# A change to a kernel

A Trainium2 kernel in Tile. Each change is traced through the code before it is run; then its result is given, and at the end why.

## The inputs

From the reference program:

~~~python
D_MODEL = 1024
BATCH = 1
SEQ = 512
DEPTH = 2
RET_HEADS = 4
RET_DK = 128
RET_DV = 128
RET_CHUNK = 128
ROPE_BASE = 10000.0
GDN_HEADS = 4
GDN_DK = 128
GDN_DV = 128
GDN_CHUNK = 64
SHORT_CONV = 4
RET_WIDTH = RET_HEADS * RET_DV
GDN_WIDTH = GDN_HEADS * GDN_DV
MIX0_OUT = RET_WIDTH + GDN_WIDTH
MIX0_SPLITS = (RET_HEADS * RET_DK, RET_HEADS * RET_DK, RET_WIDTH, RET_WIDTH,
               GDN_HEADS * GDN_DK, GDN_HEADS * GDN_DK, GDN_WIDTH, GDN_WIDTH,
               GDN_HEADS, GDN_HEADS)
MIX0_IN = sum(MIX0_SPLITS)
D_RNN = D_MODEL
LRU_BLOCKS = 8
LRU_BLOCK = D_RNN // LRU_BLOCKS
LRU_CONV = 4
LRU_C = 8.0
D_FF = ((8 * D_MODEL // 3 + 127) // 128) * 128
FFN_CONV = 3
EPS = 1e-6
N_EVEN = (DEPTH + 1) // 2
N_ODD = DEPTH // 2
HEAD_DIM = 64
BLK = 128
GRID_W = 64
WIN_HEADS = 4
WIN_KV_HEADS = 2
WINDOW = 128
MLA_HEADS = 4
MLA_Q_RANK = 256
MLA_KV_RANK = 128
MLA_NOPE = 64
MLA_ROPE = 32
MLA_V = 64
AX_HEADS = 4
AX_KV_HEADS = 2
DIFF_HEADS = 4
DIFF_QK = 32
DIFF_V = 64
def setup_inputs(seed=0):
    out = dict(first_inputs(seed))
    for name, value in second_inputs(seed + 1).items():
        if name != "x":
            out[name + "_2"] = value
    return out
def setup_inputs(seed=0):
    import zlib
    import numpy as np
    out = dict(_drawn_inputs(seed))
    spreads = {}
    factors = {'norm_ffn': 2.779,
     'gdn_out_gain': 5.445,
     'lru_b_a': 8.0,
     'lru_b_x': 8.0,
     'ffn_conv_b': 5.039,
     'norm_final': 2.689,
     'win_sink_2': 8.0,
     'mla_q_norm_2': 8.0,
     'mla_kv_norm_2': 8.0,
     'ax_q_norm_2': 8.0,
     'ax_k_norm_2': 8.0,
     'diff_lambda_2': 2.762,
     'diff_subln_2': 8.0}
    for name, (base, spread) in spreads.items():
        noise = np.random.default_rng([zlib.crc32(name.encode()), seed]).standard_normal(out[name].shape)
        drawn = base * np.exp(spread * noise) if base else spread * noise
        out[name] = __import__('jax').numpy.asarray(drawn.astype(out[name].dtype))
    for name, factor in factors.items():
        out[name] = (out[name] * factor).astype(out[name].dtype)
    return out
~~~

## The kernel

This version passes the check below. Parts that the changes do not touch are left out, as marked.

~~~python
import math
from contextlib import ExitStack, contextmanager, nullcontext
from itertools import cycle
import numpy as np
import concourse.bass as bass
import concourse.tile as tile
from concourse import mybir
F32 = mybir.dt.float32
F32R = mybir.dt.float32r
AF = mybir.ActivationFunctionType
ALU = mybir.AluOpType
AX = mybir.AxisListType
PSUM = bass.MemoryType.PSUM
P = 128
T = 512
D = 1024
KC = D // P
HALVES = (slice(0, T // 2), slice(T // 2, T))
NB = T // P
DFF = 2816
FC = DFF // P
HF = FC // 2
EPS1 = 1e-6
EPS2 = 1e-5
ALPHA = 4.0 ** 0.25
NEG = -1e30
SLOPES = [2.0 ** -(k + 1.0) for k in range(8)]
class Packer:
    def __init__(self):
        self.parts, self.at, self.n = [], {}, 0
    def add(self, name, a):
        a = np.asarray(a, np.float32).reshape(P, -1)
        self.at[name] = (self.n, a.shape[1])
        self.parts.append(a)
        self.n += a.shape[1]
    def array(self):
        return np.ascontiguousarray(np.concatenate(self.parts, axis=1))
def base_consts():
    c = Packer()
    p = np.arange(P)
    c.add("ident", np.eye(P))
    c.add("blk64", (p[:, None] // 64 == p[None, :] // 64))
    c.add("half2", p[:, None] // 64 == np.arange(2)[None, :])
    return c
def gdn_consts():
    c = Packer()
    p = np.arange(P)
    j = np.arange(64)
    c.add("tri", (p[:, None] // 64 == p[None, :] // 64) & (p[:, None] <= p[None, :]))
    c.add("e2", p[:, None] % 64 == j[None, :])
    c.add("mls", np.where(j[None, :] < p[:, None] % 64, 0.0, NEG))
    c.add("mu", np.where(j[None, :] >= p[:, None] % 64, 0.0, NEG))
    c.add("hsel", p[:, None] // 64 == np.arange(2)[None, :])
    return c
def ret_consts():
    c = Packer()
    p = np.arange(P)
    t = np.arange(T)
    half = 64
    inv = (10000.0 ** (-np.arange(half, dtype=np.float32) / np.float32(half))).astype(np.float32)
    ang = t.astype(np.float32)[None, :] * inv[:, None]
    cos, sin = np.cos(ang), np.sin(ang)
    c.add("cos", np.concatenate([cos, cos]))
    c.add("sin", np.concatenate([sin, -sin]))
    return c
def ret_decays():
    lg = np.log1p(-np.exp2(-5.0 - np.arange(4)))[:, None, None]
    rel = (np.arange(T)[None, :] - np.arange(P)[:, None])[None]
    return (np.where(rel >= 0, np.exp(lg * np.maximum(rel, 0)), 0.0) * 128.0**-0.5).astype(np.float32)
def rope_tables(pos, dim):
    inv = (10000.0 ** (-np.arange(0, dim, 2, dtype=np.float32) / np.float32(dim))).astype(np.float32)
    ang = np.asarray(pos, np.float32)[:, None] * inv[None, :]
    return np.cos(ang), np.sin(ang)
# ... lines 74 to 113 left out
def units_ft(w):
    k, n = w.shape
    return np.ascontiguousarray(w.reshape(k // P, P, n // P, P).transpose(2, 1, 0, 3)).reshape(n // P, P, k)
def units_tf(w, kper):
    k, n = w.shape
    u = k // (P * kper)
    return np.ascontiguousarray(w.reshape(u, kper, P, n).transpose(0, 2, 1, 3)).reshape(u, P, kper * n)
def cols(v):
    return np.ascontiguousarray(v.reshape(-1, P).T)
def rep(v):
    return np.repeat(np.asarray(v).reshape(1, -1), P, axis=0)
# ... lines 125 to 154 left out
HP = [0, 2, 1, 3]
# ... lines 156 to 180 left out
        def heads(m, n):
            return [m[:, 64 * k : 64 * k + 64] for k in range(n)]
# ... lines 183 to 211 left out
        def rows(m):
            return [m[64 * h : 64 * h + 64] for h in HP]
# ... lines 214 to 220 left out
            x[c, :, 16 * c + j, j] = 1.0
    o["cx"] = x.reshape(P, 512)
    o["cr"] = ret_consts().array()
    o["cd"] = ret_decays()
    o["ca"] = att_consts().array()
    return o
class Meta(dict):
    pass
def vec_index():
    shapes = {
        "norm_mix": (2, D), "norm_ffn": (2, D), "ffn_conv_w": (2, 3, 2 * DFF), "ffn_conv_b": (2, 2 * DFF),
        "ln_g_2": (2, 3, D), "ln_b_2": (2, 3, D), "mla_q_norm_2": (2, 256), "mla_kv_norm_2": (2, 128),
        "win_sink_2": (2, 4), "ax_q_norm_2": (2, 64), "ax_k_norm_2": (2, 64), "diff_lambda_2": (2, 4, 32),
        "diff_subln_2": (2, 64), "gdn_conv_w": (1, 4, 1536), "lru_conv_w": (1, 4, D), "lru_conv_b": (1, D),
        "lru_b_a": (1, D), "lru_b_x": (1, D), "lru_lambda": (1, D), "gdn_out_gain": (1, 128),
        "norm_final": (D,), "gdn_a_log": (1, 4), "gdn_dt_bias": (1, 4),
    }
    return pack_vecs({k: np.zeros(v, np.float32) for k, v in shapes.items()})
class Prog:
    def __init__(self, tc, I, ctx):
        self.tc, self.nc, self.I = tc, tc.nc, I
        nc = self.nc
        self.uid = 0
        self.open = []
        self.main = ctx.enter_context(tc.tile_pool(name="main", bufs=1))
        self.psa = ctx.enter_context(tc.tile_pool(name="psa", bufs=1, space=PSUM))
        vi = vec_index()
        self.vi = vi.at
        self.vecs = self.main.tile([P, vi.n], F32, tag="vecs", name="vecs")
        cb = base_consts()
        cbt = self.main.tile([P, cb.n], F32, tag="cb", name="cbt")
        self.ident = self.sl(cbt, cb, "ident")
        self.blk64 = self.sl(cbt, cb, "blk64")
        self.half2 = self.sl(cbt, cb, "half2")
        nc.sync.dma_start(self.vecs[:, :KC], I["vecs"][:, :KC])
        self.h = [self.main.tile([P, T], F32, tag="h", name=self.nm("h"), bufs=KC) for _ in range(KC)]
        nc.sync.dma_start(self.h[0], I["xT"][0:P, :])
        self.first = [self.weights(I["w0_ba"][0], KC)]
        for k in range(1, KC):
            nc.sync.dma_start(self.h[k], I["xT"][k * P : (k + 1) * P, :])
        self.first.append(self.weights(I["w0_gdn"][KC // 2], KC))
        nc.sync.dma_start(cbt, I["cb"])
        nc.sync.dma_start(self.vecs[:, KC:], I["vecs"][:, KC:])
        self.ones = self.main.tile([P, 1], F32, tag="ones", name="ones")
        nc.vector.memset(self.ones, 1.0)
        self.mean = self.main.tile([P, P], F32R, tag="mean", name="mean")
        self.mhalf = self.main.tile([P, 1], F32, tag="mhalf", name="mhalf")
        nc.vector.memset(self.mhalf, -0.5)
    def sl(self, t, pk, name):
        a, n = pk.at[name]
        return t[:, a : a + n]
    def v(self, name, c=None):
        a, n = self.vi[name]
        if c is None:
            return self.vecs[:, a : a + n]
        return self.vecs[:, a + c : a + c + 1]
    def nm(self, s):
        self.uid += 1
        return f"{s}_{self.uid}"
    @contextmanager
    def phase(self, name, psum, **bufs):
        with ExitStack() as ctx:
            self.pool = ctx.enter_context(self.tc.tile_pool(name=name, bufs=1, reuse_waits="tile"))
            self.bufs = bufs
            if psum is not None:
                self.psum, self.around = psum, None
                self.psp = ctx.enter_context(self.tc.tile_pool(name=name + "_ps", bufs=1, space=PSUM, reuse_waits="tile"))
            yield self.pool
    def share(self, ctx):
        self.psum = {"acc": 2, "s": 2, "t": 2, "o": 1}
        self.psp = ctx.enter_context(self.tc.tile_pool(name="ps", bufs=1, space=PSUM, reuse_waits="tile"))
    def t(self, s="t", dt=F32, tag="e"):
        return self.pool.tile([P, T], dt, tag=tag, name=self.nm(s), bufs=self.bufs[tag])
    def n(self, s="n"):
        return self.norms.tile([P, T], F32, tag="n", name=self.nm(s))
    def bct(self):
        return self.main.tile([P, T], F32, tag="bc", name=self.nm("bc"), bufs=2)
    def sm(self, n, s="sm", shape=None):
        return self.main.tile(list(shape or (P, n)), F32, tag="sm", name=self.nm(s), bufs=24)
    def acc(self):
        return self.pt(tag=next(self.around) if self.around else "acc")
    def stp(self):
        return self.psa.tile([P, T], F32, tag="st", name=self.nm("st"), bufs=1)
    def pt(self, shape=(P, T), tag="s"):
        return self.psp.tile(list(shape), F32, tag=tag, name=self.nm("ps" + tag), bufs=self.psum[tag])
    def load_const(self, pool, name, pk):
        t = pool.tile([P, pk.n], F32, tag="c_" + name, name="ct_" + name)
        self.nc.sync.dma_start(t, self.I[name])
        return t
    def load_split(self, src, n, pool=None):
        nc = self.nc
        raw = self.main.tile([P, 1024], F32, tag="wr", name=self.nm("wr"), bufs=3)
        if pool is None:
            hi = self.main.tile([P, 1024], F32R, tag="wh", name=self.nm("wh"), bufs=2)
            lo = self.main.tile([P, 1024], F32R, tag="wl", name=self.nm("wl"), bufs=2)
        else:
            hi = pool.tile([P, n], F32R, tag=self.nm("wh"), name=self.nm("wh"))
            lo = pool.tile([P, n], F32R, tag=self.nm("wl"), name=self.nm("wl"))
        nc.sync.dma_start(raw[:, :n], src)
        for a in range(0, n, 512):
            b = min(n, a + 512)
            nc.scalar.activation(hi[:, a:b], raw[:, a:b], AF.Copy)
            nc.vector.tensor_tensor(lo[:, a:b], raw[:, a:b], hi[:, a:b].bitcast(F32), op=ALU.subtract)
        return hi, lo
    def split(self, src, hi, lo):
        nc = self.nc
        nc.scalar.activation(hi, src, AF.Copy)
        nc.vector.tensor_tensor(lo, src, hi.bitcast(F32), op=ALU.subtract)
    def xpair(self, tag="x"):
        if tag == "x":
            return (
                self.main.tile([P, T], F32R, tag="x", name=self.nm("xh"), bufs=16),
                self.main.tile([P, T], F32R, tag="x", name=self.nm("xl"), bufs=16),
            )
        return self.t("ph", F32R, tag), self.t("pl", F32R, tag)
    def mm3(self, ps, wh, wl, xh, xl, start, stop):
        nc = self.nc
        nc.tensor.matmul(ps, wh, xh, start=start, stop=False)
        nc.tensor.matmul(ps, wh, xl, start=False, stop=False)
        nc.tensor.matmul(ps, wl, xh, start=False, stop=stop)
    def weights(self, src, nk, tag=None):
# ... lines 342 to 348 left out
        for k0 in range(0, nk, 8):
            n = min(8, nk - k0)
            raw = self.main.tile([P, 1024], F32, tag="wr", name=self.nm("wr"), bufs=3)
            nc.sync.dma_start(raw[:, : n * P], src[:, k0 * P : (k0 + n) * P])
            for j0 in range(0, n, 4):
                m = min(4, n - j0)
                hi, lo = self.xpair(tag)
                self.split(raw[:, j0 * P : (j0 + m) * P], hi[:, : m * P], lo[:, : m * P])
                out += [(hi[:, k * P : (k + 1) * P], lo[:, k * P : (k + 1) * P]) for k in range(m)]
        return out
    def mac(self, W, X, cols=slice(0, T), tag=None, off=None):
        ps = self.pt(tag=tag) if tag else self.acc()
        o = ps[:, : cols.stop - cols.start]
        if off is not None:
            self.nc.tensor.matmul(o, self.mean[:], off[:, cols], start=True, stop=False)
        for k, (wh, wl) in enumerate(W):
            self.mm3(o, wh, wl, X[k][0][:, cols], X[k][1][:, cols], k == 0 and off is None, k == len(W) - 1)
        return ps
    def proj(self, src, X, nk=KC):
        return self.mac(self.weights(src, nk), X)
    def chunks(self, srcs, X, evac, group, lag=0):
        W = [self.weights(srcs[i], KC, None if i < 2 else "m") for i in range(group)]
        for cols in HALVES:
            for i in range(group):
                evac(i, self.mac(W[i], X, cols), cols)
                next(self.tail, None)
        for i, ps in self.lagged(srcs[group:], X, lag):
            evac(group + i, ps, slice(0, T))
    def rsq(self, out, src, scale, eps):
        nc = self.nc
        nc.vector.tensor_scalar(out, src, scale, eps, op0=ALU.mult, op1=ALU.add)
        self.invroot(out)
    def invroot(self, t):
        self.nc.gpsimd.tensor_tensor(t, t, self.mhalf[:, 0:1].to_broadcast(list(t.shape)), op=ALU.pow)
    def tok_sums(self, sqs):
        ps = self.stp()
        for tb in range(NB):
            for j, sq in enumerate(sqs):
                self.nc.tensor.matmul(
                    ps[:, tb : tb + 1], sq[:, tb * P : (tb + 1) * P], self.ones[:, 0:1], start=j == 0, stop=j == len(sqs) - 1
                )
        return ps
    def spread(self, rs, ps=None):
        ps = ps or self.stp()
        for j in range(rs.shape[1]):
            self.nc.tensor.transpose(ps[:, j * P : (j + 1) * P], rs[:, j : j + 1].to_broadcast([P, P]), self.ident)
        return ps
    def bcast(self, rs):
        ps = self.spread(rs)
        bc = self.bct()
        self.nc.scalar.copy(bc[:], ps[:])
        return bc
    def rms_in(self, h, gain, first=False):
        nc = self.nc
        X, tot = [], self.bct()
        sqs = [tot] + [self.main.tile([P, T], F32, tag="x", name=self.nm("sq"), bufs=16) for _ in range(KC - 2)] + [self.bct()]
        for k in range(KC):
            hi, lo = self.xpair()
            sq = sqs[k]
            if first and k in (3, 5):
                nc.vector.tensor_tensor(sq[:], h[k][:], h[k][:], op=ALU.mult)
            elif k < KC - 1:
                nc.scalar.activation(sq[:], h[k][:], AF.Square)
            if 0 < k < KC - 1:
                nc.gpsimd.tensor_tensor(tot[:], tot[:], sq[:], op=ALU.add)
            g = self.v(gain, k)
            nc.scalar.activation(hi[:], h[k][:], AF.Copy, scale=g)
            nc.vector.scalar_tensor_tensor(
                out=lo[:], in0=h[k][:], scalar=g, in1=hi[:].bitcast(F32), op0=ALU.mult, op1=ALU.subtract
            )
            if k == KC - 1:
                nc.scalar.activation(sq[:], h[k][:], AF.Square)
            X.append((hi, lo))
        def scale():
            ps = self.tok_sums((tot, sq))
            rs = self.sm(NB, "rs")
            self.rsq(rs[:], ps[:, :NB], 1.0 / D, EPS1)
            return self.bcast(rs[:])
        return X, scale
    def lagged(self, srcs, X, lag):
        made = []
        for i, src in enumerate(srcs):
            made.append((i, self.proj(src, X)))
            if len(made) > lag:
                yield made.pop(0)
        yield from made
    def conv_ffn(self, h, l):
        nc, I = self.nc, self.I
        X, scale = self.rms_in(h, f"norm_ffn{l}")
        bc = None
        for half in range(2):
            mid, c = [], []
            chs = [part * FC + j for j in range(half * HF, half * HF + HF) for part in range(2)]
            for i, ps in self.lagged([I[f"wu{l}"][ch] for ch in chs], X, 2 if half == 0 else 0):
                ch = chs[i]
                bc = bc if bc is not None else scale()
                u = self.t("u")
                nc.vector.tensor_tensor(u[:], ps[:], bc[:], op=ALU.mult)
                e = self.t("cv")
                nc.scalar.activation(e[:], u[:], AF.Identity, bias=self.v(f"fcb{l}", ch), scale=self.v(f"fcw{l}2", ch))
                for s in (1, 2):
                    nc.vector.scalar_tensor_tensor(
                        out=e[:, s:], in0=u[:, : T - s], scalar=self.v(f"fcw{l}{2 - s}", ch), in1=e[:, s:],
                        op0=ALU.mult, op1=ALU.add,
                    )
# ... lines 454 to 458 left out
                nc.gpsimd.tensor_tensor(gate[:], gate[:], val[:], op=ALU.mult)
                hi, lo = self.xpair("m")
                self.split(gate[:], hi[:], lo[:])
                mid.append((hi, lo))
            for nb in range(KC):
                ps = self.proj(I[f"wd{l}"][nb][:, half * HF * P : (half + 1) * HF * P], mid, HF)
                nc.vector.tensor_tensor(h[nb][:], ps[:], h[nb][:], op=ALU.add)
    def conv4(self, u, pre, ch, bias=None):
        nc = self.nc
        e = self.t("cv")
        if bias is None:
            nc.scalar.activation(e[:], u[:], AF.Copy, scale=self.v(f"{pre}3", ch))
        else:
            nc.vector.tensor_scalar(e[:], u[:], self.v(f"{pre}3", ch), bias, op0=ALU.mult, op1=ALU.add)
        for s in (1, 2, 3):
            nc.vector.scalar_tensor_tensor(
                out=e[:, s:], in0=u[:, : T - s], scalar=self.v(f"{pre}{3 - s}", ch), in1=e[:, s:],
                op0=ALU.mult, op1=ALU.add,
            )
        return e
    def lru_mixer(self, h):
        with self.phase("lru", {"acc": 3, "s": 4}, e=10, q=2, r=16, g=8, a=8) as pool:
            return self.lru_body(h, pool)
    def lru_body(self, h, pool):
        nc, I = self.nc, self.I
        lam = self.v("llam")
        ab = self.sm(KC)
        nc.scalar.activation(ab[:], lam, AF.Abs)
        ex = self.sm(KC)
        nc.scalar.activation(ex[:], ab[:], AF.Exp, scale=-1.0)
        ln = self.sm(KC)
        nc.scalar.activation(ln[:], ex[:], AF.Ln, bias=self.ones[:, 0:1])
        mx = self.sm(KC)
        nc.vector.tensor_scalar(mx[:], lam, -1.0, 0.0, op0=ALU.mult, op1=ALU.max)
        cl = self.sm(KC, "cl")
        nc.vector.tensor_tensor(cl[:], mx[:], ln[:], op=ALU.add)
        nc.vector.tensor_scalar(cl[:], cl[:], -8.0, None, op0=ALU.mult)
        X, scale = self.rms_in(h, "norm_mix1")
        wah, wal = self.load_split(I["wl_a"][0], D, pool)
        wxh, wxl = self.load_split(I["wl_x"][0], D, pool)
        st, xs = [], []
        after = last = None
        def gates(n):
            nonlocal last
            xr, xh, xl = xs[n]
            s = slice(n * P, (n + 1) * P)
            pr = self.pt()
            self.mm3(pr[:], wah[:, s], wal[:, s], xh[:], xl[:], True, True)
            pi = self.pt()
            self.mm3(pi[:], wxh[:, s], wxl[:, s], xh[:], xl[:], True, True)
            r = self.t("r", tag="r")
            i = self.t("i", tag="r")
            with self.tc.issue_after(after) if after else nullcontext():
                nc.scalar.activation(r[:], pr[:], AF.Sigmoid, bias=self.v("lba", n))
                last = nc.scalar.activation(i[:], pi[:], AF.Sigmoid, bias=self.v("lbx", n)).ins
            nc.gpsimd.tensor_tensor(i[:], i[:], xr[:], op=ALU.mult)
            a = self.t("a", tag="a")
            st.append((a, r, i))
        def decay(n):
            nonlocal after
            with self.tc.issue_after(last):
                for m in range(n - 4, n):
                    a, r, i = st[m]
                    nc.scalar.activation(a[:], r[:], AF.Exp, scale=cl[:, m : m + 1])
                    after = nc.scalar.activation(r[:], r[:], AF.Tanh, scale=cl[:, m : m + 1]).ins
                    q = self.t("q", tag="q")
                    nc.gpsimd.tensor_tensor(q[:], a[:], a[:], op=ALU.mult)
                    nc.vector.scalar_tensor_tensor(out=r[:], in0=q[:], scalar=1.0, in1=r[:], op0=ALU.add, op1=ALU.mult)
        xp = self.lagged([I["wl_in"][KC + n] for n in range(KC)], X, 2)
        bc = None
        for n in range(KC + 1):
            if n < KC:
# ... lines 531 to 535 left out
                xh, xl = self.xpair("e")
                self.split(xr[:], xh[:], xl[:])
                xs.append((xr, xh, xl))
            if n > 0:
# ... lines 540 to 550 left out
        for n in range(KC):
            a, q, ix = st[n]
            with self.tc.issue_after(after):
                nc.scalar.activation(q[:], q[:], AF.Sqrt, scale=-1.0)
            nc.gpsimd.tensor_tensor(q[:], q[:], ix[:], op=ALU.mult)
            nc.vector.tensor_tensor_scan(ix[:], a[:], q[:], 0.0, ALU.mult, ALU.add)
        ys = []
        for n in range(KC):
# ... lines 559 to 561 left out
            hi, lo = self.xpair("r")
            self.split(g[:], hi[:], lo[:])
            ys.append((hi, lo))
        self.add_out(h, "wl_out", ys)
        return h
    def add_out(self, h, w, ys):
        for nb in range(KC):
            ps = self.proj(self.I[w][nb], ys)
            self.nc.vector.tensor_tensor(h[nb][:], ps[:], h[nb][:], op=ALU.add)
    def split_x(self, h):
        X = []
        for k in range(KC):
            hi, lo = self.xpair()
            self.split(h[k][:], hi[:], lo[:])
            X.append((hi, lo))
        return X
    def total(self, tot, new, eng):
        if tot is None:
            return new
        t = self.n("tot")
        eng.tensor_tensor(t[:], tot[:], new[:], op=ALU.add)
        return t
    def out_norm(self, x, src, Y, c, l, s, late=2, out=None):
        nc = self.nc
        E = KC - late
        nk = len(Y)
        def put(nb, ps, cols):
            xs = x[nb][:, cols]
            nc.vector.scalar_tensor_tensor(
                out=xs, in0=ps[:, : cols.stop - cols.start], scalar=c, in1=xs, op0=ALU.mult, op1=ALU.add
            )
        off = self.norms.tile([P, T], F32R, tag="n", name=self.nm("off"))
        if c * ALPHA == 0.5:
            nc.gpsimd.tensor_tensor(off[:], x[0][:], x[1][:], op=ALU.add)
        else:
            nc.scalar.copy(off[:], x[0][:])
        s1, s2 = None, None
        def square(k):
            nonlocal s2
            sq = self.n("sq")
            nc.scalar.activation(sq[:], x[k][:], AF.Square)
            if s2 is None:
                s2 = sq
            else:
                nc.gpsimd.tensor_tensor(s2[:], s2[:], sq[:], op=ALU.add)
        for nb in range(E):
            put(nb, self.mac(self.weights(src(nb), nk), Y, off=off), slice(0, T))
            square(nb)
            s1 = self.total(s1, x[nb], nc.gpsimd if self.around else nc.vector)
        W = [self.weights(src(nb), nk, "m") for nb in range(E, KC)]
        X = [] if out is not None else [self.xpair() for _ in range(KC)]
        def products(cols, tags):
            n = cols.stop - cols.start
            sh = s1[:, cols]
            for i, nb in enumerate(range(E, KC)):
                put(nb, self.mac(W[i], Y, cols, tags and tags[i % 2], off), cols)
                xs = x[nb][:, cols]
                sq = self.n("sq")
                nc.scalar.activation(sq[:, :n], xs, AF.Square)
                if nb < KC - 1:
                    new = self.n("s1")
                    nc.vector.tensor_tensor(new[:, :n], sh, xs, op=ALU.add)
                    sh = new[:, :n]
                    nc.vector.tensor_tensor(s2[:, cols], s2[:, cols], sq[:, :n], op=ALU.add)
            return (sh, xs), (s2[:, cols], sq[:, :n])
        def stats(cols, sums):
            tb = (cols.stop - cols.start) // P
            n = tb * P
            ps = self.stp()
            for g, parts in enumerate(sums):
                for j in range(tb):
                    for a, part in enumerate(parts):
# ... lines 634 to 636 left out
                        )
            m = self.sm(2 * tb, "m")
            nc.vector.tensor_scalar(m[:], ps[:, : 2 * tb], 1.0 / D, None, op0=ALU.mult)
            mu = m[:, :tb]
            v = self.sm(tb, "v")
            nc.vector.tensor_tensor(v[:], mu, mu, op=ALU.mult)
            f = self.sm(tb, "f")
            nc.vector.scalar_tensor_tensor(
                out=f[:], in0=m[:, tb:], scalar=EPS2 / ALPHA**2, in1=v[:], op0=ALU.add, op1=ALU.subtract
            )
            self.invroot(f[:])
            bc = self.n("bc")
            nc.scalar.copy(bc[:, :n], self.spread(mu, self.pt(tag="o"))[:, :n])
            for k in range(KC):
                eng = nc.vector if k < 4 else nc.gpsimd
                eng.tensor_tensor(x[k][:, cols], x[k][:, cols], bc[:, :n], op=ALU.subtract)
            return self.spread(f[:], self.pt(tag="o"))[:, :n]
        def norm(cols, f, ks):
            for k in ks:
                g, b = self.v(f"lng{l}{s}", k), self.v(f"lnb{l}{s}", k)
                xs = x[k][:, cols]
                nc.vector.scalar_tensor_tensor(out=xs, in0=xs, scalar=g, in1=f, op0=ALU.mult, op1=ALU.mult)
                if out is None:
                    hi, lo = X[k][0][:, cols], X[k][1][:, cols]
                    nc.scalar.activation(hi, xs, AF.Identity, bias=b)
                    nc.vector.scalar_tensor_tensor(
                        out=lo, in0=xs, scalar=b, in1=hi.bitcast(F32), op0=ALU.add, op1=ALU.subtract
                    )
                nc.scalar.activation(xs, xs, AF.Identity, bias=b)
                if out is not None:
                    nc.sync.dma_start(out[k * P : (k + 1) * P, cols], xs)
        def tail():
            f = stats(HALVES[1], sums)
            yield
            for k in range(0, KC, 4):
                norm(HALVES[1], f, range(k, k + 4))
                yield
        f = stats(HALVES[0], products(HALVES[0], None))
        norm(HALVES[0], f, range(4))
        sums = products(HALVES[1], None if self.around else "st")
        norm(HALVES[0], f, range(4, KC))
        self.tail = tail()
# ... lines 679 to 682 left out
    def swiglu(self, x, X, l, s, out=None, scale=None):
# ... lines 684 to 686 left out
        for half in range(2):
            mid, sg = [], {}
            def evac(i, ps, cols):
# ... lines 690 to 700 left out
                else:
# ... lines 702 to 704 left out
                    nc.vector.tensor_tensor(g, ps[:, :n], g, op=ALU.mult)
                    self.split(g, mid[j][0][:, cols], mid[j][1][:, cols])
            srcs = []
            for j in range(half * HF, half * HF + HF):
# ... lines 709 to 723 left out
    def mixer0(self, h):
        bufs = dict(e=5, z=4, v=4, q=5, k=4, k2=4, qd=4, r=7, o=4, dm=1, w=4)
        with self.phase("mix0", {"acc": 3, "s": 3, "r": 1}, **bufs) as pool:
            return self.mixer0_body(h, pool)
    def b3(self, ap, n=P):
        return ap.unsqueeze(2).to_broadcast([P, NB, n])
    def v3(self, t):
        return t[:].rearrange("p (b t) -> p b t", b=NB)
    def by_token(self, out, x, c):
        for tb in range(NB):
            q = slice(tb * P, (tb + 1) * P)
            self.nc.scalar.activation(out[:, q], x[:, q], AF.Copy, scale=c[:, tb : tb + 1])
    def trans4(self, src, dst, sl=None):
        for tb in range(NB):
            q = slice(tb * P, (tb + 1) * P)
            self.nc.tensor.transpose(dst[:, q], src[:, q], self.ident)
    def copy_act(self, src, s="cp", tag="e"):
        t = self.t(s, tag=tag)
        self.nc.scalar.copy(t[:], src)
        return t
    def mixer0_body(self, h, pool):
# ... lines 745 to 749 left out
        def keep(s, n, shape=None):
            return pool.tile(list(shape or (P, n)), F32, tag=s, name=s)
# ... lines 752 to 770 left out
        ps, psk = (self.mac(w, X) for w in self.first)
# ... lines 772 to 806 left out
        ones = pool.tile([P, P], F32, tag="ones", name="onesq")
# ... lines 808 to 849 left out
        def head(hd, ss, zt):
# ... lines 851 to 885 left out
            L = pool.tile([P, NB, 64], F32, tag="L", name=f"L{hd}", bufs=4)
            A = pool.tile([P, NB, 64], F32, tag="A", name=f"A{hd}", bufs=4)
# ... lines 888 to 909 left out
        def step():
            for g in list(going):
                if next(g, going) is going:
                    going.remove(g)
# ... lines 914 to 942 left out
        pr = self.t("prd", tag="w")[:].rearrange("p (c j) -> p c j", j=32)
        for i in range(1, 32):
# ... lines 945 to 949 left out
            )
            nc.vector.tensor_reduce(xb[:, i, :], pr[:, :, : i + 1], axis=AX.X, op=ALU.add, negate=True)
        for c in range(2):
            nc.sync.dma_start(xscr[:, :, 16 * c : 16 * c + 16], xb[64 * c : 64 * c + 64])
        us, wTs = [], []
        for hd in range(4):
# ... lines 956 to 961 left out
            for a in range(4):
                r = slice(32 * a, 32 * a + 32)
                nc.sync.dma_start(
                    Dv[r, :, r],
                    xscr.rearrange("(t h a) i j -> a h i t j", h=4, a=4)[a, hd],
# ... lines 967 to 970 left out
            DT = self.t("DT", tag="q")
# ... lines 972 to 976 left out
            B = self.copy_act(pb[:], "B", "q")
            pe = self.pt()
            for tb in range(NB):
                q = slice(tb * P, (tb + 1) * P)
                nc.tensor.matmul(pe[:, q], Dm[:, q], B[:, q], start=True, stop=True)
            nc.vector.tensor_tensor(DT[:], DT[:], pe[:], op=ALU.subtract)
            pu = self.pt()
            for tb in range(NB):
# ... lines 985 to 992 left out
        S = [None] * 4
        og = [self.t("og", tag="z") for _ in range(4)]
        for c in range(8):
# ... lines 996 to 999 left out
            for hd in range(4):
# ... lines 1001 to 1004 left out
                else:
                    vn = pool.tile([P, P], F32, tag="vn", name=self.nm("vn"), bufs=6)
# ... lines 1007 to 1014 left out
                if c < 7:
                    Sn = pool.tile([P, P], F32, tag="S", name=self.nm("S"), bufs=8)
# ... lines 1017 to 1024 left out
                    S[hd] = Sn
                nc.scalar.copy(og[hd][r, q], ps[r, P : 2 * P])
        rk_ = ret_consts()
        cr = self.load_const(pool, "cr", rk_)
        cos, sin = self.sl(cr, rk_, "cos"), self.sl(cr, rk_, "sin")
        nc.vector.tensor_tensor(cos, cos, bc[:], op=ALU.mult)
        nc.vector.tensor_tensor(sin, sin, bc[:], op=ALU.mult)
        orr = []
        for hd in range(4):
# ... lines 1034 to 1050 left out
            dm = self.t("dm", tag="dm")
            nc.sync.dma_start(dm, I["cd"][hd])
            s0, s1, s2 = (self.t("sT", tag="r") for _ in range(3))
            sT = [s0, s1, s2, s1[:, 3 * P :]]
# ... lines 1055 to 1072 left out
        for n in range(8):
            o = outs[n]
            ro = self.sm(NB, "ro")
            sq = self.t("sq")
            nc.gpsimd.tensor_tensor(sq[:], o[:], o[:], op=ALU.mult)
            nc.vector.tensor_reduce(ro[:], self.v3(sq), axis=AX.X, op=ALU.add)
            self.rsq(ro[:], ro[:], 1.0 / P, EPS1)
            nc.vector.tensor_tensor(self.v3(o), self.v3(o), self.b3(ro[:]), op=ALU.mult)
            po = self.pt(tag="r")
# ... lines 1082 to 1092 left out
            hi, lo = self.xpair(("v", "k", "k2", "qd")[n // 2])
            self.split(sg[:], hi[:], lo[:])
            ys.append((hi, lo))
        self.add_out(h, "w0_out", ys)
        return h
    def dram(self, name, shape):
        return self.nc.dram_tensor(name, list(shape), F32, kind="Internal").ap()
    def diff_consts(self):
        nc = self.nc
        self.lamt = []
        for l in range(2):
            lam_init = 0.8 - 0.6 * math.exp(-0.3 * l)
            lv = self.v(f"lam{l}").rearrange("p (a d) -> p a d", a=4)
            pr = self.main.tile([P, 2, 32], F32, tag="lp", name=self.nm("lp"))
            for a in range(2):
                nc.vector.tensor_tensor(pr[:, a, :], lv[:, 2 * a, :], lv[:, 2 * a + 1, :], op=ALU.mult)
            sm = self.sm(2)
            nc.vector.tensor_reduce(sm[:], pr[:], axis=AX.X, op=ALU.add)
            nc.scalar.activation(sm[:], sm[:], AF.Exp)
            nl = self.main.tile([P, 1], F32, tag=f"nl{l}", name=f"nl{l}")
            nc.vector.tensor_tensor(nl[:], sm[:, 1:2], sm[:, 0:1], op=ALU.subtract)
            nc.vector.tensor_scalar(nl[:], nl[:], lam_init, None, op0=ALU.subtract)
            sg = self.main.tile([P, 1], F32, tag=f"sg{l}", name=f"sg{l}")
            nc.vector.tensor_scalar(sg[:], self.v(f"subln{l}"), 1.0 - lam_init, None, op0=ALU.mult)
            self.lamt.append((nl, sg))
    def ca(self, name):
        return self.sl(self.catile, self.ak, name)
    def split_scaled(self, src, hi, lo, scale):
        nc = self.nc
        nc.scalar.activation(hi, src, AF.Copy, scale=scale)
        nc.vector.scalar_tensor_tensor(out=lo, in0=src, scalar=scale, in1=hi.bitcast(F32), op0=ALU.mult, op1=ALU.subtract)
    def values(self, src, pair, tag="acc"):
        nc = self.nc
# ... lines 1126 to 1129 left out
        for h in range(pair):
            x = self.pool.tile([P, NB, P], F32R, tag="v", name=self.nm("v"), bufs=self.bufs["v"])
            s = pv[:].rearrange("p (b c) -> p b c", b=NB)[:, :, 64 * h : 64 * h + 64]
            nc.scalar.activation(x[:, :, 0:64], s, AF.Copy)
            nc.vector.tensor_tensor(x[:, :, 64:128], s, x[:, :, 0:64].bitcast(F32), op=ALU.subtract)
            out.append(x)
        return out
    def scores(self, q, k, r, qb, k0, k1):
        ps = self.pt()
        qs = slice(qb * P, (qb + 1) * P)
        self.mm3(ps[:, : k1 - k0], q[0][r, qs], q[1][r, qs], k[0][r, k0:k1], k[1][r, k0:k1], True, True)
        return ps
    def softmax(self, p, ps, n, sums, dist=None, slope=1.0, sink=None):
        nc = self.nc
        st = self.main.tile([P, 2], F32, tag="ss", name=self.nm("ss"), bufs=24)
        if dist is None:
            nc.vector.tensor_reduce(st[:, 0:1], ps[:, :n], axis=AX.X, op=ALU.max, negate=True)
            nc.scalar.activation(p[:, :n], ps[:, :n], AF.Exp, bias=st[:, 0:1], accum_out=sums)
        else:
            nc.vector.tensor_tensor_reduce(
                out=p[:, :n], in0=ps[:, :n], in1=dist, scale=-slope, scalar=3e38, op0=ALU.add, op1=ALU.min, accum_out=st[:, 0:1]
            )
            if sink is not None:
                nc.vector.scalar_tensor_tensor(
                    out=st[:, 0:1], in0=sink, scalar=-1.0, in1=st[:, 0:1], op0=ALU.mult, op1=ALU.min
                )
            nc.scalar.activation(p[:, :n], p[:, :n], AF.Exp, bias=st[:, 0:1], scale=-1.0, accum_out=sums)
        if sink is not None:
            nc.scalar.activation(st[:, 1:2], sink, AF.Exp, bias=st[:, 0:1])
            nc.vector.tensor_tensor(sums, sums, st[:, 1:2], op=ALU.add)
    def sums(self):
        return self.main.tile([P, 2, NB], F32, tag="su", name=self.nm("su"), bufs=6)
    def pv(self, ps, su, v, y, slot, band=False):
        nc = self.nc
        v = v[0][v[1]]
        acc = self.pt(tag="o")
        for kb in range(NB):
            qbs = range(max(0, kb - 1), min(NB, kb + 2)) if band else range(NB)
            q = slice(qbs[0] * P, (qbs[-1] + 1) * P)
            pt = self.pt(tag="t")
            for qb in qbs:
                t, k0 = ps[qb]
                nc.tensor.transpose(pt[:, qb * P : (qb + 1) * P], t[:, kb * P - k0 : (kb + 1) * P - k0], self.ident)
            hi, lo = self.xpair("pt")
            self.split(pt[:, q], hi[:, q], lo[:, q])
            f = q
            if band and kb == 0:
                nc.gpsimd.memset(hi[:, q.stop :].bitcast(F32), 0.0)
                f = slice(0, T)
            if kb == 0:
                nc.tensor.matmul(acc[:, f], v[:, kb, :], hi[:, f], start=True, stop=False)
            nc.tensor.matmul(acc[0:64, q], v[:, kb, 0:64], lo[:, q], start=False, stop=False)
            if kb > 0:
                nc.tensor.matmul(acc[:, q], v[:, kb, :], hi[:, q], start=False, stop=kb == NB - 1)
        t = self.t("fold", tag="pt")
        nc.scalar.copy(t[0:64, :], acc[64:128, :])
        nc.vector.tensor_tensor(y[64 * slot : 64 * slot + 64, :], acc[0:64, :], t[0:64, :], op=ALU.add)
        if slot == 1:
            nc.vector.reciprocal(su[:], su[:])
            rb = self.t("rb", tag="pt")
            nc.scalar.activation(
                rb[:].rearrange("p (b h d) -> p h b d", h=2, b=NB), su[:].unsqueeze(3).to_broadcast([P, 2, NB, 64]), AF.Copy
            )
            bc = self.pt(tag="t")
            self.trans4(rb, bc)
            nc.vector.tensor_tensor(y[:], y[:], bc[:], op=ALU.mult)
    def dense_head(self, q, k, r, v, y, slot, su):
        ps = []
        for qb in range(NB):
            s = self.scores(q, k, r, qb, 0, T)
            p = self.n("p")
            self.softmax(p, s, T, su[:, slot, qb : qb + 1])
            ps.append((p, 0))
        self.after(ps, su, v, y, slot)
    def after(self, *head, **kw):
        next(self.fillers, None)
        if self.open:
            a, k = self.open.pop()
            self.pv(*a, **k)
        if head:
            self.open.append((head, kw))
    def y(self):
        return self.t("y", tag="y")
    def split_y(self, y, tag):
        hi, lo = self.xpair(tag)
        self.split(y[:], hi[:], lo[:])
        return hi, lo
    def mixers(self, x, X, l):
        nc, I = self.nc, self.I
        wi, wv, wx = I[f"wi{l}"], I[f"wv{l}"], I[f"wx{l}"]
        self.ak = att_consts()
        self.catile = self.load_const(self.pool, "ca", self.ak)
        c = [self.y() for _ in range(3)]
        kr = self.t("kr")
        def evac(i, ps, cols):
            n = cols.stop - cols.start
            if i < 3:
                nc.scalar.copy(c[i][:, cols], ps[:, :n])
            else:
                nc.vector.tensor_tensor(kr[0:64, cols], ps[0:64, :n], self.ca("mlak")[0:64, cols], op=ALU.mult)
        self.chunks([wi[j] for j in range(4)], X, evac, 4)
        pr = self.acc()
        nc.tensor.matmul(pr[:], self.ca("sel")[0:64, :], kr[0:64, :], start=True, stop=True)
        krot = self.y()
        nc.scalar.copy(krot[:], pr[:])
        ks = [self.xpair("m") for _ in range(4)]
        for hi, lo in ks:
            nc.scalar.activation(hi[64:128, :], krot[64:128, :], AF.Copy)
            nc.vector.tensor_tensor(lo[64:128, :], krot[64:128, :], hi[64:128, :].bitcast(F32), op=ALU.subtract)
        rs = self.sm(2 * NB, "rs")
        for g, (cs, n) in enumerate(((c[:2], 256.0), (c[2:], 128.0))):
            sqs = []
            for c_ in cs:
                sqs.append(self.t("sq"))
                nc.scalar.activation(sqs[-1][:], c_[:], AF.Square)
            ps = self.tok_sums(sqs)
            self.rsq(rs[:, NB * g : NB * g + NB], ps[:, :NB], 1.0 / n, EPS2)
        bcs = [self.bcast(rs[:, NB * g : NB * g + NB]) for g in range(2)]
        cn = []
        for j in range(3):
            g = self.v(f"mqn{l}", j) if j < 2 else self.v(f"mkn{l}", 0)
            nc.vector.scalar_tensor_tensor(
                out=c[j][:], in0=c[j][:], scalar=g, in1=bcs[j // 2][:], op0=ALU.mult, op1=ALU.mult
            )
            hi, lo = self.xpair("m")
            self.split(c[j][:], hi[:], lo[:])
            cn.append((hi, lo))
        pa = self.proj(wv[1], X)
        wkh, wkl = self.load_split(I[f"wuk{l}"][0], 512)
        wqh, wql = self.load_split(I[f"wuq{l}"][0], 1024)
        self.around = cycle(("acc", "acc", "s", "s"))
        qs, vs, va = [], [], []
        for pair in range(2):
            ps = self.acc()
            s = slice(pair * P, (pair + 1) * P)
            self.mm3(ps[:], wkh[:, s], wkl[:, s], cn[2][0][:], cn[2][1][:], True, True)
            for j in range(2):
                hi, lo = ks[2 * pair + j]
                t = ps
                if j:
                    t = self.t("kn")
                    nc.scalar.activation(t[0:64, :], ps[64:128, :], AF.Copy)
                nc.scalar.activation(hi[0:64, :], t[0:64, :], AF.Copy)
                nc.vector.tensor_tensor(lo[0:64, :], t[0:64, :], hi[0:64, :].bitcast(F32), op=ALU.subtract)
            for hd in (2 * pair, 2 * pair + 1):
                ps = self.acc()
                for k in range(2):
                    s = slice(k * 512 + hd * P, k * 512 + (hd + 1) * P)
                    self.mm3(ps[:], wqh[:, s], wql[:, s], cn[k][0][:], cn[k][1][:], k == 0, k == 1)
                q = self.t("q")
                nc.vector.tensor_tensor(q[:], ps[:], self.ca("mlaq"), op=ALU.mult)
                hi, lo = self.xpair("m")
                self.split(q[:], hi[:], lo[:])
                qs.append((hi, lo))
            if pair == 0:
                va += self.values(pa, 2, "t")
            ps = self.acc()
            s = slice(256 + pair * P, 256 + (pair + 1) * P)
            self.mm3(ps[:], wkh[:, s], wkl[:, s], cn[2][0][:], cn[2][1][:], True, True)
            vs += self.values(ps, 2, "t")
        self.around = None
        nl, sg = self.lamt[l]
        q3, k3, ax, vd, qw, vw, ys = {}, {}, {}, [], {}, [], []
        Y1 = [None] * 4
        axc, axs = (self.ca(n).rearrange("p (b d) -> p b d", b=NB) for n in ("axc", "axs"))
        wo = I[f"wo{l}"]
        def stack(src, order, name):
            out = [self.t(name, F32R, "m") for _ in range(4)]
            for b in range(4):
                for a, i in enumerate(order):
                    nc.sync.dma_start(
                        out[b][32 * a : 32 * a + 32, :].bitcast(F32), src[i][32 * b : 32 * b + 32, :].bitcast(F32)
                    )
            return out
        def diff_q(pair):
            q = self.xpair("m")
            ps = self.proj(wi[4 + pair], X)
            self.split_scaled(ps[:], q[0][:], q[1][:], self.ca(f"dsc{pair}"))
            q3[pair] = stack(q, (0, 0, 1), "q3")
        def diff_k(pair):
            k = self.xpair("m")
            ps = self.proj(wi[6 + pair], X)
            self.split(ps[:], k[0][:], k[1][:])
            k3[pair] = stack(k, (0, 1, 0), "k3")
        def diff_norm(n):
            y = ys[n]
            sq = self.t("sq")
            nc.scalar.activation(sq[:], y[:], AF.Square)
            yield
            ps = self.stp()
            for tb in range(NB):
                nc.tensor.matmul(
                    ps[:, 2 * tb : 2 * tb + 2], sq[:, tb * P : (tb + 1) * P], self.half2, start=True, stop=True
                )
            rs = self.sm(2 * NB, "rs")
            self.rsq(rs[:], ps[:, : 2 * NB], 1.0 / 64.0, EPS2)
            rb = self.t("rb")
            nc.vector.tensor_copy(
                rb[:].rearrange("p (g d) -> p g d", d=64), rs[:].unsqueeze(2).to_broadcast([P, 2 * NB, 64])
            )
            yield
# ... lines 1331 to 1333 left out
        def axial(j):
# ... lines 1335 to 1340 left out
            nc.scalar.activation(b[:], pt[:], AF.Square)
            rr = self.sm(8)
            nc.vector.tensor_reduce(rr[:], b[:].rearrange("p (g d) -> p g d", d=64), axis=AX.X, op=ALU.add)
            self.rsq(rr[:], rr[:], 1.0 / 64, EPS2)
            a = self.t("axt", tag="m")
            av = a[:].rearrange("p (g d) -> p g d", d=64)
# ... lines 1347 to 1368 left out
            else:
                self.split(pt[:], hi[:], lo[:])
        def window(j):
            ps = self.proj(wi[8 + j], X)
            qw[j] = hi, lo = self.xpair("m")
            if j < 2:
                self.split_scaled(ps[:], hi[:], lo[:], self.ca(f"wsc{j}"))
            else:
                self.split(ps[:], hi[:], lo[:])
        def wo_first(nb):
            ps = self.proj(wo[nb][:, : 4 * P], Y1, 4)
            nc.vector.scalar_tensor_tensor(
                out=x[nb][:], in0=ps[:], scalar=1.0 / ALPHA, in1=x[nb][:], op0=ALU.mult, op1=ALU.add
            )
# ... lines 1383 to 1435 left out
        self.fillers = fill()
        for pair in range(2):
            y, su = self.y(), self.sums()
            ys.append(y)
            for j in range(2):
                hd = 2 * pair + j
                self.dense_head(qs[hd], ks[hd], slice(0, P), (vs, hd), y, j, su)
        for j in range(2):
            y, su = self.y(), self.sums()
            ys.append(y)
            for kv in range(2):
                self.dense_head(ax[j], ax[2], slice(64 * kv, 64 * kv + 64), (va, kv), y, kv, su)
        for pair in range(2):
            q, k = q3[pair], k3[pair]
            y, su, su1 = self.y(), self.sums(), self.sums()
            ys.append(y)
            for jj in range(2):
                ps = []
                for qb in range(NB):
                    b0 = 384 - P * qb
                    pm, s0, s1 = [], su[:, jj, qb : qb + 1], su1[:, jj, qb : qb + 1]
                    for m in range(2):
# ... lines 1458 to 1461 left out
                        bias = self.ca("ali")[:, b0 : b0 + T]
                        self.softmax(p, s, T, s1 if m else s0, bias, SLOPES[4 + 2 * pair + jj])
                        pm.append(p)
                    p0, p1 = pm
# ... lines 1466 to 1472 left out
                    ps.append((p0, 0))
                self.after(ps, su, (vd, 2 * pair + jj), y, jj)
        for j in range(2):
            y, su = self.y(), self.sums()
            ys.append(y)
            for kv in range(2):
# ... lines 1479 to 1496 left out
    def conv_phase(self, name):
        return self.phase(name, {"acc": 7}, m=30, e=12)
    def ffn_phase(self, name):
        self.around = cycle(("acc", "acc", "s", "s", "t", "t", "o"))
        return self.phase(name, None, m=38, e=6)
    def att_phase(self, name):
        self.around = None
        return self.phase(name, None, m=24, v=8, pt=4, e=5, y=4, p1=1)
def program(tc, I, out):
    with ExitStack() as ctx:
# ... lines 1507 to 1515 left out
        p.norms = ctx.enter_context(tc.tile_pool(name="norms", bufs=8, reuse_waits="tile"))
        p.share(ctx)
        for l in range(2):
            with p.ffn_phase(f"g{l}0"):
                if l == 0:
                    X, scale = p.rms_in(h, "norm_final")
                    X = p.swiglu(h, X, l, 0, scale=scale)
                else:
                    X = p.swiglu(h, X, l, 0)
            with p.att_phase(f"a{l}"):
                X = p.mixers(h, X, l)
            with p.ffn_phase(f"g{l}1"):
                X = p.swiglu(h, X, l, 1, out=out if l == 1 else None)
def kernel(**inputs):
    import concourse.bacc as bacc
    from concourse.bass_utils import run_bass_kernel_spmd
    arrays = layout(inputs)
    nc = bacc.Bacc("TRN2", target_bir_lowering=False, num_devices=1)
    I = {k: nc.dram_tensor(k, v.shape, F32, kind="ExternalInput").ap() for k, v in arrays.items()}
    out = nc.dram_tensor("outT", (D, T), F32, kind="ExternalOutput").ap()
    with tile.TileContext(nc) as tc:
        program(tc, I, out)
    r = run_bass_kernel_spmd(nc, [arrays], core_ids=[0])
    return np.ascontiguousarray(r.results[0]["outT"].T)[None]
~~~

## The check

Each version is built for the chip and then run in the instruction-level simulator with its race detector on. The run must end, and the outputs must be finite and agree with the reference within bounds. A version can fail by a data race, a semaphore race, a deadlock, NaN or inf, wrong values, a read of memory that it has not written, or a refusal by the build. The simulator fills memory that was never written with NaN and refuses most reads of bytes that still belong to an earlier tile. Tile gives a tile its slot at its first write; tiles of one tag take their slots in the order in which the code first writes them, while other ready work may be reordered; a deadlock over slots is found when the kernel is built.

## Change 1, to the kernel above

~~~diff
--- before.py
+++ after.py
@@ -1181,9 +1181,7 @@
             nc.tensor.matmul(acc[0:64, q], v[:, kb, 0:64], lo[:, q], start=False, stop=False)
             if kb > 0:
                 nc.tensor.matmul(acc[:, q], v[:, kb, :], hi[:, q], start=False, stop=kb == NB - 1)
-        t = self.t("fold", tag="pt")
-        nc.scalar.copy(t[0:64, :], acc[64:128, :])
-        nc.vector.tensor_tensor(y[64 * slot : 64 * slot + 64, :], acc[0:64, :], t[0:64, :], op=ALU.add)
+        nc.vector.tensor_tensor(y[64 * slot : 64 * slot + 64, :], acc[0:64, :], acc[64:128, :], op=ALU.add)
         if slot == 1:
             nc.vector.reciprocal(su[:], su[:])
             rb = self.t("rb", tag="pt")
~~~

### Trace

1. The diff has one hunk, in `pv`.
- Removed: `t = self.t("fold", tag="pt")`, an SBUF tile [128, 512] fp32 of tag "pt" (4 slots in `att_phase`).
- Removed: `nc.scalar.copy(t[0:64, :], acc[64:128, :])`, a ScalarE read of the PSUM tile `acc` (tag "o", 1 slot).
- Altered: the VectorE `tensor_tensor` add into `y[64 * slot : 64 * slot + 64, :]` now takes `acc[0:64, :]` and `acc[64:128, :]`. It took `acc[0:64, :]` and `t[0:64, :]` before.

2. Where each operand lives. `acc = self.pt(tag="o")`, and `pt` returns `self.psp.tile(list(shape), F32, ...)`. `share` makes `psp` with `space=PSUM`, and `att_phase` passes `psum` as None, so that pool stays in use. The shape [128, 512] fp32 is 2048 bytes per partition, one whole bank. `y` comes from `self.t("y", tag="y")`, the SBUF phase pool. The old add had one PSUM input and one SBUF input. The new add has two tensor inputs, both [64, 512] views of one PSUM bank, starting at partitions 0 and 64.

3. Are both halves of `acc` written before the read? Dense case, `q = slice(0, 512)`, with `v[:, kb, :]` of 128 columns:
- kb = 0: `matmul(acc[:, f], v[:, 0, :], hi[:, f], start=True)` writes partitions 0..127, columns 0..511. Then `matmul(acc[0:64, q], v[:, 0, 0:64], lo[:, q])` adds to partitions 0..63.
- kb = 1 and 2: the `lo` matmul adds to 0..63, the `hi` matmul to 0..127.
- kb = 3: the same, with `stop=True` on the last.
Band case: kb = 0 has `q` = 0:256, the memset zeroes `hi[:, 256:]`, and `f = slice(0, T)` makes the starting matmul cover all 512 columns. kb = 1 has `q` = 0:384, kb = 2 has 128:512, kb = 3 has 256:512. The `start=True` matmul on `acc[:, f]` writes every byte that the new add reads, so no unwritten PSUM is touched.

4. What does the upper half hold? In `values`, `x[:, :, 0:64]` is the high part of the value and `x[:, :, 64:128]` is the remainder. So partitions 0..63 of `acc` hold vh·ph + vh·pl and partitions 64..127 hold vl·ph. The sum wanted is lower plus upper, and the new line names exactly that sum. The shapes agree at [64, 512] for both inputs and for the output, with slot 0 writing `y[0:64]` and slot 1 writing `y[64:128]`.

5. Which waits go with the removed lines? The ScalarE copy waited on the last matmul into `acc`, and the add waited on the copy through `t`. The add itself reads `acc[0:64, :]` and now `acc[64:128, :]`, so its own read-after-write edges to the matmuls cover both halves. The next head's `start=True` matmul into the single "o" slot waits for the release of `acc`, whose only reader is now the add. ScalarE no longer touches that bank, which leaves TensorE and VectorE, ordered by the data dependency. Neighbours on VectorE are the `lo` subtract of `split` before it and, for slot 1, `nc.vector.reciprocal(su[:], su[:])` after it, on other tiles. No ordering is lost.

6. Slots of tag "pt". Per call the old order was hi, lo four times, then `fold`, then `rb` for slot 1: 9 or 10 tiles over 4 slots. The new count is 8 or 9. Each hi/lo pair is released by its own kb's matmuls, and `rb` by `trans4`. One tile fewer cannot close a cycle, and the slot size stays at 2048 bytes.

7. Is the new operand pair legal for VectorE? The Trainium skill, "PSUM — Partial Sum Buffer", states that a VectorE instruction may take at most one tensor input from PSUM. Given two, trn2 reads the second as zeros and raises no error. The exceptions are pointer scalars and the match-load pairs. `acc[64:128, :]` is a full [64, 512] tensor input of a plain `tensor_tensor`, so neither exception applies. The removed copy was what moved the upper half into SBUF and kept the add at one PSUM input. The line breaks the rule on every call of `pv`, the first being issued from `self.after` during the second `dense_head` of layer 0.

8. How would that show? On the chip the term vl·ph would drop silently, a loss the size of the float32r rounding remainder, finite and possibly over the bounds. The check builds for the chip before it simulates, and this is an operand combination that the hardware rules do not allow, fixed in the traced instruction and independent of data or schedule. The Trainium skill does not give the builder's message for it. The start-partition comparison in "VectorE: DVE Perf Modes" concerns SBUF inputs, so partitions 0 and 64 in PSUM are not a second fault.

9. Weighing. Coverage, ordering and slots all closed on printed lines. One fault remains, certain in every trace of `pv`: two PSUM tensor inputs on one VectorE instruction. It is met at build time, ahead of any simulated value. Wrong values from a zeroed second input rank below it, since they need the build to let the instruction through. The forecast is a refusal by the build at the new `tensor_tensor` line.

Verdict before the run: the build refuses it (chance of passing: 4 in 100).

### Result

The version was refused by the build.

~~~text
AssertionError: tensor_tensor: in0 and in1 cannot both be in PSUM; an instruction reads at most one non-scalar input from PSUM (copy one to SBUF first)
  line 1440, in mixers: self.dense_head(qs[hd], ks[hd], slice(0, P), (vs, hd), y, j, su)
  line 1201, in dense_head: self.after(ps, su, v, y, slot)
  line 1206, in after: self.pv(*a, **k)
  line 1184, in pv: nc.vector.tensor_tensor(y[64 * slot : 64 * slot + 64, :], acc[0:64, :], acc[64:128, :], op=ALU.add)
~~~

## Trying a fix

Step 7 found it: the refused `in0` and `in1` at line 1184, in `pv`, are `acc[0:64, :]` and `acc[64:128, :]`. One half must reach SBUF first; `y`'s own rows can hold it, so the `fold` tile stays removed.

~~~diff
--- before.py
+++ after.py
@@ -1182,5 +1182,8 @@
             if kb > 0:
                 nc.tensor.matmul(acc[:, q], v[:, kb, :], hi[:, q], start=False, stop=kb == NB - 1)
-        nc.vector.tensor_tensor(y[64 * slot : 64 * slot + 64, :], acc[0:64, :], acc[64:128, :], op=ALU.add)
+        own = slice(64 * slot, 64 * slot + 64)
+        other = slice(64 - 64 * slot, 128 - 64 * slot)
+        nc.scalar.copy(y[own, :], acc[other, :])
+        nc.vector.tensor_tensor(y[own, :], acc[own, :], y[own, :], op=ALU.add)
         if slot == 1:
             nc.vector.reciprocal(su[:], su[:])
~~~

The add now has one PSUM input and one SBUF input, both starting at partition `64 * slot`, and sums the same halves in either order. `y` is first written by ScalarE instead of VectorE, at the same place in tag order; the add waits for that copy. Tag "pt" still has one tile fewer per call. The remaining risk is the earlier wait for a `y` slot on ScalarE, which should be small. The check should pass. Chance of passing: 93 in 100.

The patched version passed the check.

The run confirms that the patched `pv` builds and agrees with the reference; it was not run on a chip. The patch cures the fault: the add has one PSUM input, and both halves are still summed. It gives up the removal of the ScalarE copy, which now needs `y`'s slot before it can run, but it keeps the `fold` tile out of tag "pt". The printed code shows no other place to mend.

## Why change 1 failed

The deciding rule is in the message, and the Trainium skill, "PSUM — Partial Sum Buffer", gives the same limit for VectorE: at most one tensor input of an instruction may come from PSUM. Two partition ranges of one tile count as two inputs. Before the change, the staging copy into `t[0:64, :]` protected the add, since it left only `acc[0:64, :]` in PSUM.

On a chip. The build refuses this version, so no program exists and nothing reaches a chip.

The trace in hindsight. Step 7 decided it, and the printed call chain agrees with its placing of the first offending call, though the chain names the loop and not the value of `hd`. The result settles the doubt in step 8: the builder asserts on this operand pair, so the wrong values ranked second in step 9 are never reached. Step 8's expectation that the build checks the rule was an inference, not a printed fact. Step 4 rested on `values`, whose first lines are left out; the patched version sums the same two halves and agrees with the reference, which bears that step out. Steps 5 and 6 on ordering and slots were not run for the failing version. In the patched version ScalarE reads the bank of `acc` again, so that part of step 5 does not carry over, while the count of "pt" tiles in step 6 does. Step 5's remark that ScalarE no longer touches that bank holds only for `acc` in `pv`: in `stats`, `nc.scalar.copy(bc[:, :n], self.spread(mu, self.pt(tag="o"))[:, :n])` also reads a tile of tag "o", which has one slot in the same pool.

To carry over. When a change removes a PSUM-to-SBUF staging copy and feeds a VectorE instruction directly, follow each tensor input (pointer scalars and the match-load pairs do not count) back to its pool and count those in PSUM: the limit is one, and a `tensor_tensor` with two, even two partition ranges of one tile, is refused.
